# A change to a kernel

A Trainium2 kernel in raw Bass. Each change is traced through the code before it is run; then its result is given, and at the end why.

## The inputs

From the reference program:

~~~python
D_MODEL = 1024
BATCH = 1
SEQ = 2048
DEPTH = 1
CTX_LEN = 256
GRID_W = 64
D_MIX = D_MODEL
CHUNK = 128
EPS = 1e-6
RET_HEADS = 4
RET_WIDTH = D_MIX // 2
RET_DK = RET_WIDTH // RET_HEADS
RET_DV = RET_WIDTH // RET_HEADS
ROPE_BASE = 10000.0
SSD_WIDTH = D_MIX - RET_WIDTH
SSD_HEADDIM = 64
SSD_HEADS = SSD_WIDTH // SSD_HEADDIM
SSD_GROUPS = 2
SSD_HPG = SSD_HEADS // SSD_GROUPS
SSD_STATE = 128
SSD_CONV = 5
SSD_CONV_CH = SSD_WIDTH + 2 * SSD_GROUPS * SSD_STATE
D_PROJ = 4 * RET_WIDTH + SSD_WIDTH + SSD_CONV_CH + 2 * SSD_HEADS
MOE_GROUPS = 4
EXPERTS_PER_GROUP = 8
N_EXPERTS = MOE_GROUPS * EXPERTS_PER_GROUP
TOP_K = 2
D_EXPERT = D_MODEL // 2
MOE_BLOCK = 128
kernel_name = "hybrid_retention_ssd_hmoe_prefix_dit"
~~~

The reference program's inputs, by name, type and shape:

~~~text
x: float32 [1, 2048, 1024]
c: float32 [1, 1024]
ctx: float32 [1, 256, 1024]
c_ctx: float32 [1024]
w_mod: float32 [1, 1024, 6144]
b_mod: float32 [1, 6144]
norm_pre_mix: float32 [1, 1024]
norm_post_mix: float32 [1, 1024]
norm_pre_ffn: float32 [1, 1024]
norm_post_ffn: float32 [1, 1024]
w_in: float32 [1, 1024, 3600]
w_out: float32 [1, 1024, 1024]
ret_decay_f: float32 [1, 4]
ret_decay_b: float32 [1, 4]
ret_gn_w: float32 [1, 512]
ssd_conv_w: float32 [1, 5, 1024]
ssd_conv_b: float32 [1, 1024]
ssd_dt_bias_f: float32 [1, 8]
ssd_dt_bias_b: float32 [1, 8]
ssd_a_log_f: float32 [1, 8]
ssd_a_log_b: float32 [1, 8]
ssd_d: float32 [1, 8]
ssd_norm_w: float32 [1, 512]
moe_w_rg: float32 [1, 1024, 4]
moe_b_rg: float32 [1, 4]
moe_w_re: float32 [1, 4, 1024, 8]
moe_b_re: float32 [1, 4, 8]
moe_w_gate: float32 [1, 32, 1024, 512]
moe_w_up: float32 [1, 32, 1024, 512]
moe_w_down: float32 [1, 32, 512, 1024]
~~~

## The kernel

This version passes the check below. Parts that the changes do not touch are left out, as marked.

~~~python
from contextlib import ExitStack
import numpy as np
import concourse.bass as bass
from concourse import mybir
F32 = mybir.dt.float32
I32 = mybir.dt.int32
F32R = mybir.dt.float32r
U32 = mybir.dt.uint32
ALU = mybir.AluOpType
ACT = mybir.ActivationFunctionType
AX = mybir.AxisListType.X
P = 128
D = 1024
KD = D // P
SEQ = 2048
CTX = 256
NT = (SEQ + CTX) // P
NCT = CTX // P
NL = SEQ // P
# ... lines 20 to 30 left out
NE = 32
DE = 512
STRIDE = SEQ
SKIP = 1 << 20
IDS = 5
# ... lines 36 to 38 left out
    def __init__(self, sem, per=1, credit=0):
        self.sem, self.per, self.credit = sem, per, credit
    def at(self, turn, n=None):
        return turn * self.per + (self.credit + (self.per if n is None else n))
class Landing:
    def __init__(self, sems, dmas=1, credit=0):
        self.sems, self.dmas, self.credit = sems, dmas, credit
    def sem(self, slot):
        return self.sems[slot]
    def at(self, use):
        return use * (16 * self.dmas) + (16 * self.dmas + self.credit)
# ... lines 50 to 57 left out
    def counter(self, name, per=1, credit=0):
        return Counter(self.semaphore(name), per, credit)
# ... lines 60 to 65 left out
    def sb(self, name, shape, dt=F32, stack=None):
        return (stack or self.keep).enter_context(self.nc.sbuf_tensor(name, shape, dt))
    def ps(self, name, shape, stack):
        return stack.enter_context(self.nc.psum_tensor(name, shape, F32))
def pairs(eng, first, last):
    with eng.Fori(0, (last - first) // 2) as i:
        for s in range(2):
            yield i * 2 + (first + s), i, s
# ... lines 74 to 92 left out
def routing_globals_of(kit):
    return {
# ... lines 95 to 97 left out
        "slots": kit.sb("slots", [P, 2, NL], I32),
        "blocks": kit.sb("blocks", [1, NE], I32),
        "e_raw": kit.sb("e_w_whole", [P, 3, THIRD]),
    }
def tile_of(dram, t, lo=None, hi=None):
    v = dram[bass.ds(t, 1), :, :] if lo is None else dram[bass.ds(t, 1), :, lo:hi]
    return v.rearrange("o p f -> p (o f)")
def modulation(nc, kit, io, g, dram):
    NMOD = 4
    with ExitStack() as st:
# ... lines 108 to 127 left out
        row = kit.counter("mod_row", 1, credit=2)
# ... lines 129 to 132 left out
        def _(sp):
# ... lines 134 to 140 left out
            def load_mod(t):
                if t >= 2:
                    sp.wait_ge(row_acc.sem, row_acc.at(t - 2))
                    sp.wait_ge(row.sem, row.at(t - 2))
# ... lines 145 to 172 left out
        def _(pe):
            pe.sem_inc(row_acc.sem, row_acc.credit)
            pe.wait_ge(spread.sem, spread.at(0))
            for t, use, s in pairs(pe, 0, NMOD):
                pe.wait_ge(w_in.sem(s), w_in.at(use))
                pe.wait_ge(row.sem, row.at(t - 2))
# ... lines 179 to 181 left out
            pe.wait_ge(row.sem, row.at(NMOD - 1))
# ... lines 183 to 187 left out
        def _(dve):
            dve.sem_inc(row.sem, row.credit)
# ... lines 190 to 196 left out
            for t, splits in enumerate(((0,), (1, 2), (3,), ())):
                dve.wait_ge(row_acc.sem, row_acc.at(t))
                dve.wait_ge(w_in.sem(t % 2), w_in.at(t // 2))
                nc.vector.tensor_tensor(shift_scale[:, t * 512:(t + 1) * 512], acc[:, t % 2], bm[:, t % 2], ALU.add).then_inc(row.sem, 1)
# ... lines 201 to 203 left out
            dve.wait_ge(row.sem, row.at(NMOD - 1))
# ... lines 205 to 208 left out
            nc.vector.scalar_tensor_tensor(out=g["cols"][:, 1], in0=g["cols"][:, 1], scalar=1.0,
                                           in1=ncol[:, :, None].to_broadcast([P, KD, 2]), op0=ALU.add, op1=ALU.mult)
            low(4)
            low(5)
def rstd_root(nc, g, pool, eps_added, turn, n, out, ssq, count):
    w = out.shape[-1]
    nc.gpsimd.tensor_tensor(out, ssq, g["eps"][:, EPS_OF[count]:EPS_OF[count] + w], ALU.add).then_inc(eps_added.sem, 1)
    pool.wait_ge(eps_added.sem, eps_added.at(turn, n))
    return nc.gpsimd.tensor_tensor(out, out, g["neghalf"][:, 0:w], ALU.pow)
def projection(nc, kit, io, g, dram):
# ... lines 219 to 234 left out
    with ExitStack() as st:
# ... lines 236 to 252 left out
        x_in = kit.landing("x_in", 2)
# ... lines 254 to 259 left out
        wls = kit.counter("w_low_ready")
# ... lines 261 to 267 left out
        hTl = kit.counter("hT_low_ready", 2, credit=2)
# ... lines 269 to 294 left out
        def taken(p, o, ctx):
# ... lines 296 to 298 left out
        def _(sp):
            xsrc = io["x"].rearrange("o (t p) d -> (o t) p d", p=P)
            wsrc = io["w_in"].rearrange("o (k p) f -> p (o k) f", p=P)
            def load_x(t, pair):
                for j in range(2):
                    sp.wait_ge(xnorm.sem, xnorm.at(t - 1, j + 1))
                    src = io["ctx"][0, j * P:(j + 1) * P, :] if pair is None else tile_of(xsrc, pair * 2 + j)
                    sp.dma_start(xt[:, j], src).then_inc(x_in.sem(j), 16)
            def load_w(chunk):
                for n, (c, ks) in enumerate(PIECES):
                    if c != chunk:
                        continue
                    if n >= 2:
                        sp.wait_ge(wls.sem, wls.at(n - 2))
# ... lines 313 to 320 left out
            def store(p, turn, pair, ctx):
                if ctx and p:
                    sp.wait_ge(edve[p].sem, edve[p].at(turn, taken(p, 6, ctx)))
                    sp.wait_ge(eact[p].sem, eact[p].at(turn, taken(p, 8, ctx)))
# ... lines 325 to 327 left out
                if p:
                    sp.dma_start(dram["dt"][:, bass.ds(pair * (2 * P), 2 * P)], dt).then_inc(dt_out.sem(0), 16)
                    sp.dma_start(dram["ch"][:, :, bass.ds(pair * (2 * P), 2 * P)].rearrange("c p t -> p c t"), ch[:]).then_inc(ch_out.sem(0), 16)
                first = (0, 3 * 512)[p]
                lo, hi = (SKIPPED[p] * 256 if ctx else 0), (3 * 512, 2 * 512)[p]
                for j in range(2):
                    if lo < hi:
                        sp.dma_start(tile_of(dram["tok"], pair * 2 + j, first + lo, first + hi), tok[:, j, lo:hi]).then_inc(tok_out.sem(j), 16)
# ... lines 336 to 365 left out
        def _(pool):
            def roots(first, last):
                with pool.Fori(first, last) as t:
# ... lines 369 to 372 left out
            pool.dma_start(dram["ys"], io["x"].rearrange("o t d -> (o t) d")).then_inc(ys_init.sem(0), 16)
# ... lines 374 to 376 left out
        def _(act):
# ... lines 378 to 380 left out
            def square(t, j):
                act.wait_ge(x_in.sem(j), x_in.at(t))
                act.wait_ge(xTd.sem, xTd.at(t - 1, j + 1))
                nc.scalar.activation(xn[:, j], xt[:, j], ACT.Square, accum_out=stat[:, j, 0:1]).then_inc(ssq.sem, 1)
            def modulate(t, s, j, ctx):
                act.wait_ge(xTd.sem, xTd.at(t, j + 1))
                act.wait_ge(hTl.sem, hTl.at(t, j) if j else hTl.at(t - 1))
# ... lines 388 to 430 left out
        def _(pe):
# ... lines 432 to 445 left out
            def products(t, p, turn, s, ctx, o):
                c, j = OUTS[p][o]
                bank = acc[:, o % NB]
                if c in LAST:
                    pe.wait_ge(wls.sem, wls.at(LAST[c]))
# ... lines 451 to 467 left out
            def body(t, p, turn, s, ctx, following):
                pe.wait_ge(hTl.sem, hTl.at(t))
# ... lines 470 to 482 left out
        def _(dve):
# ... lines 484 to 487 left out
            dve.sem_inc(hTl.sem, hTl.credit)
# ... lines 489 to 491 left out
            def low_h(t, s, j):
                dve.wait_ge(hTh.sem, hTh.at(t, j + 1))
                part, high_ = (h[:, s, :, j * P:(j + 1) * P] for h in (hl, hh))
                nc.vector.tensor_tensor(part, hraw[:], high_.bitcast(F32), ALU.subtract).then_inc(hTl.sem, 1)
            def low(chunk):
                for n, (c, ks) in enumerate(PIECES):
                    if c == chunk:
                        whole, high_, low_ = piece(n)
                        dve.wait_ge(whs.sem, whs.at(n))
                        nc.vector.tensor_tensor(low_, whole, high_.bitcast(F32), ALU.subtract).then_inc(wls.sem, 1)
            def turned(t, turn, j, n, o):
# ... lines 503 to 515 left out
                nc.vector.tensor_tensor(to, to, ra[:], ALU.add).then_inc(edve[0].sem, 1)
# ... lines 517 to 538 left out
            def between():
                for c in LEAVES:
                    low(c)
                dve.wait_ge(wls.sem, wls.at(len(PIECES) - 1))
            turns(dve, body, between)
def convolution(nc, kit, io, g, dram):
    NMOD = 8
    W = CTX + SEQ + 8
    LAT = CTX + 4
    NS = NT * SH
    with ExitStack() as st:
# ... lines 550 to 571 left out
        rows = kit.ps("mod_rows", [P, 2, 512], st)
# ... lines 573 to 588 left out
        sums = kit.counter("dt_sums_ready")
# ... lines 590 to 592 left out
        def _(sp):
# ... lines 594 to 609 left out
            sp.dma_start(dtc[:], dram["dt"]).then_inc(raw_in.sem(0), 16)
            sp.wait_ge(padded.sem, padded.at(0))
            def load(t, use, s):
                sp.wait_ge(tap.sem, tap.at(t - 2 + 1, 0))
                src = tile_of(dram["ch"], t)
                sp.dma_start(u[:, s, 2:2 + CTX], src[:, 0:CTX]).then_inc(u_in.sem(s), 16)
                sp.dma_start(u[:, s, LAT + 2:LAT + 2 + SEQ], src[:, CTX:CTX + SEQ]).then_inc(u_in.sem(s), 16)
            def store(t, use, s):
                sp.wait_ge(silu.sem, silu.at(t))
                dst = tile_of(dram["u"], t)
                sp.dma_start(dst[:, 0:CTX], v[:, s, 2:2 + CTX]).then_inc(u_out.sem(s), 16)
                sp.dma_start(dst[:, CTX:CTX + SEQ], v[:, s, LAT + 2:LAT + 2 + SEQ]).then_inc(u_out.sem(s), 16)
            for s in range(2):
                src = tile_of(dram["ch"], s)
                sp.dma_start(u[:, s, 2:2 + CTX], src[:, 0:CTX]).then_inc(u_in.sem(s), 16)
                sp.dma_start(u[:, s, LAT + 2:LAT + 2 + SEQ], src[:, CTX:CTX + SEQ]).then_inc(u_in.sem(s), 16)
# ... lines 626 to 633 left out
        def _(pool):
# ... lines 635 to 648 left out
            done = 1
            for t in range(NMOD):
# ... lines 651 to 654 left out
                row, half = t // 2, slice(t % 2 * 512, (t % 2 + 1) * 512)
                part = g["mod"][:, row, half]
                nc.gpsimd.tensor_tensor(part, part, bm[:, t * 512:(t + 1) * 512], ALU.add).then_inc(gained.sem, 1)
                done += 1
                if row == 2:
                    pool.wait_ge(gained.sem, done)
                    nc.gpsimd.tensor_scalar(part, part, 1.0, None, ALU.add).then_inc(gained.sem, 1)
                    done += 1
                if row != 1:
                    pool.wait_ge(gained.sem, done)
                    nc.gpsimd.tensor_tensor(part, part, nrow[:, {0: 0, 2: 1, 3: 2}[row], half], ALU.mult).then_inc(gained.sem, 1)
                    done += 1
        @block.tensor
        def _(pe):
# ... lines 669 to 679 left out
            m.then_inc(sums.sem, 1)
            pe.wait_ge(spread.sem, spread.at(0))
            for t, use, s in pairs(pe, 0, NMOD):
                pe.wait_ge(wm_in.sem(s), wm_in.at(use))
                pe.wait_ge(mcopy.sem, mcopy.at(t - 2))
                for k in range(KD):
                    m = nc.tensor.matmul(rows[:, s], lat[:, k], wm[:, s, k], start=(k == 0), stop=(k == KD - 1))
                m.then_inc(mrow.sem, 1)
        @block.scalar
        def _(act):
# ... lines 690 to 699 left out
            act.wait_ge(sums.sem, sums.at(0))
# ... lines 701 to 712 left out
            with act.Fori(0, NCH // 2) as i:
                for s in range(2):
                    t = i * 2 + s
                    act.wait_ge(mrow.sem, mrow.at(t))
                    nc.scalar.activation(g["mod"][:].rearrange("p a b -> p (a b)")[:, bass.ds(t * 512, 512)], rows[:, s], ACT.Copy).then_inc(mcopy.sem, 1)
# ... lines 718 to 721 left out
        def _(dve):
# ... lines 723 to 730 left out
            step(nc.vector.tensor_tensor(y[:], acc[:, 0, 0:NT * 16].rearrange("p (t d h) -> p t d h", t=NT, d=2), bias[:].unsqueeze(1).to_broadcast([P, NT, 2, SH]), ALU.add))
            dve.wait_ge(dact.sem, 2)
            step(nc.vector.tensor_scalar(z[:], r[:], 2.0, None, ALU.add))
# ... lines 734 to 737 left out
            for k in range(6, 0, -1):
                step(nc.vector.scalar_tensor_tensor(out=r[:], in0=r[:], scalar=1.0 / (2 * k + 1), in1=raw[:], op0=ALU.add, op1=ALU.mult))
            step(nc.vector.scalar_tensor_tensor(out=r[:], in0=r[:], scalar=1.0, in1=z[:], op0=ALU.add, op1=ALU.mult))
# ... lines 741 to 744 left out
            nc.vector.scalar_tensor_tensor(out=dt[:], in0=r[:], scalar=2.0, in1=y[:], op0=ALU.mult, op1=ALU.add).then_inc(tabs.sem, 1)
# ... lines 746 to 754 left out
            for h in range(RH):
                last = nc.vector.scalar_tensor_tensor(out=g["DT"][:, h], in0=rel[:, 0], scalar=lg[:, 0, h:h + 1], in1=g["DT"][:, h], op0=ALU.mult, op1=ALU.add)
            step(last)
# ... lines 758 to 762 left out
            with dve.Fori(0, NCH // 2) as i:
                for s in range(2):
# ... lines 765 to 768 left out
                    for k in range(CONV):
                        wk = conv_w(cw, t, k)
                        if k == 0:
                            nc.vector.tensor_scalar(v[:, s, 2:2 + n], u[:, s, 0:n], wk, conv_w(cb, t, None), ALU.mult, ALU.add).then_inc(tap.sem, 1)
                        else:
                            dve.wait_ge(tap.sem, tap.at(t, k))
                            nc.vector.scalar_tensor_tensor(out=v[:, s, 2:2 + n], in0=u[:, s, k:k + n], scalar=wk, in1=v[:, s, 2:2 + n], op0=ALU.mult, op1=ALU.add).then_inc(tap.sem, 1)
def conv_w(w, t, k):
    if k is None:
        return w[:, bass.ds(t, 1)]
    return w[:, k, bass.ds(t, 1)]
def heads(v, n):
    return v.unsqueeze(2).to_broadcast([P, v.shape[1], n])
def tile_row(t4, t, k):
    return t4[:, bass.ds(t, 1), k, :].rearrange("p o h -> p (o h)")
def states(nc, kit, io, g, dram):
    TURNS = NT + NCT
    with ExitStack() as st:
# ... lines 787 to 791 left out
        sb = kit.sb("s_sb", [P, 2, 2, 512], stack=st)
# ... lines 793 to 818 left out
        def _(sp):
            def load(t, ring, use, s, tile, back, state, stored):
# ... lines 821 to 823 left out
                sp.dma_start(kv[:, n], tile_of(dram["tok"], tile, 512, 3 * 512)).then_inc(kv_in.sem(n), 16)
                sp.wait_ge(turned.sem, turned.at(t - 4))
                sp.dma_start(uc[:, n], dram["u"][0:6, :, bass.ds(tile * P, P)].rearrange("c p t -> p c t")).then_inc(u_in.sem(n), 16)
# ... lines 827 to 867 left out
        def _(act):
            act.sem_inc(bts.sem, bts.credit)
            def body(t, ring, use, s, tile, back, state, stored):
                if stored:
                    act.wait_ge(news.sem, news.at(t - 1))
                    act.dma_start(tile_of(dram["sb"], tile), state[:, s].rearrange("p a b -> p (a b)")).then_inc(s_out.sem(s), 16)
# ... lines 874 to 880 left out
        def _(dve):
            dve.sem_inc(xws.sem, xws.credit)
            dve.sem_inc(news.sem, news.credit)
            def body(t, ring, use, s, tile, back, state, stored):
# ... lines 885 to 897 left out
                for n in (1, 0):
                    nc.vector.tensor_tensor(state[:, 1 - s, n], sd[:, n], up[:, s, n], ALU.add).then_inc(news.sem, 1)
            turns(dve, body)
def mixing(nc, kit, io, g, dram):
    with ExitStack() as st:
        tok = kit.sb("m_tok", [P, 2, 5 * 512], stack=st)
        uc = kit.sb("m_u", [P, 2, NCH, P], stack=st)
        sb = kit.sb("m_sb", [P, 2, 2, 512], stack=st)
# ... lines 906 to 972 left out
        def _(sp):
# ... lines 974 to 981 left out
            def issue(t, use, s, tile):
                sp.dma_start(uc[:, s], dram["u"][:, :, bass.ds(tile * P, P)].rearrange("c p t -> p c t")).then_inc(u_in.sem(s), 16)
                sp.dma_start(tok[:, s], tile_of(dram["tok"], tile, 0, 5 * 512)).then_inc(tok_in.sem(s), 16)
                sp.dma_start(sb[:, s].rearrange("p a b -> p (a b)"), tile_of(dram["sb"], tile)).then_inc(sb_in.sem(s), 16)
# ... lines 986 to 1031 left out
        def _(pe):
# ... lines 1033 to 1044 left out
            def body(t, use, s):
# ... lines 1046 to 1083 left out
                if there(t + 1):
# ... lines 1085 to 1097 left out
                    for half in range(2):
                        for d in range(2):
                            m = nc.tensor.matmul(bank[:, 5 + half], g["tri"][:, 1 + 2 * d], dav[:, d, half * 512:(half + 1) * 512], start=(d == 0), stop=(d == 1))
# ... lines 1101 to 1103 left out
        def _(act):
            for x in (left, exps, ssq):
                act.sem_inc(x.sem, x.credit)
            def steps(t):
                act.wait_ge(gate.sem, gate.at(t - 1, 1))
                for h in range(SH):
                    m = nc.scalar.activation(G[:, h], g["tri"][:, 0], ACT.Identity,
                                             scale=g["dd"][:, bass.ds(t + NCT, 1), 0, h:h + 1].rearrange("p a b -> p (a b)"),
                                             bias=g["dd"][:, bass.ds(t + NCT, 1), 1, h:h + 1].rearrange("p a b -> p (a b)"))
                m.then_inc(spreads.sem, 1)
            def body(t, use, s):
# ... lines 1115 to 1134 left out
                if there(t):
                    act.wait_ge(ret_gated.sem, ret_gated.at(t))
                    act.wait_ge(yssdn.sem, yssdn.at(t))
                    act.dma_start(tile_of(dram["y"], t + NCT), yc[:, s]).then_inc(y_out.sem(s), 16)
# ... lines 1139 to 1142 left out
        def _(dve):
            for x in (qdec, xws, sTs, gate, news, yrs, ysum, yssdn):
                dve.sem_inc(x.sem, x.credit)
            def body(t, use, s):
                if there(t):
# ... lines 1148 to 1162 left out
                    nc.vector.tensor_tensor(g["sf"][:, 1 - s, 0], sd[:, 0], bank[:, 4], ALU.add).then_inc(news.sem, 1)
# ... lines 1164 to 1171 left out
                    nc.vector.tensor_tensor(g["sf"][:, 1 - s, 1], sd[:, 1], bank[:, 7], ALU.add).then_inc(news.sem, 1)
# ... lines 1173 to 1180 left out
                    nc.vector.tensor_tensor(t3[:], t3[:], bank[:, 1], ALU.add).then_inc(ysum.sem, 1)
                    dve.wait_ge(ysum.sem, ysum.at(t, 3))
                    dve.wait_ge(skip.sem, skip.at(t))
                    nc.vector.tensor_tensor(t2[:], t2[:], xd[:], ALU.add).then_inc(ysum.sem, 1)
                    dve.wait_ge(ysum.sem, ysum.at(t, 4))
                    nc.vector.tensor_tensor(t3[:], t3[:], t2[:], ALU.add).then_inc(ysum.sem, 1)
# ... lines 1187 to 1202 left out
def residual(nc, kit, io, g, dram):
    with ExitStack() as st:
# ... lines 1205 to 1216 left out
        x1 = kit.sb("r_x1", [P, 2, D], stack=st)
        h2 = kit.sb("r_h2", [P, 2, D], stack=st)
        pT = kit.ps("r_pT", [P, KD, P], st)
        py = kit.ps("r_py", [P, 2, 2, 512], st)
# ... lines 1221 to 1223 left out
        first = kit.sb("o_first_slot", [P, NE], stack=st)
        row = kit.sb("o_row", [P, NL], I32, stack=st)
        token = kit.sb("o_token", [P, NL, 2, IDS], I32, stack=st)
        row_f = kit.sb("o_row_number", [P, NL], stack=st)
        none = kit.sb("o_none", [P, NE * STRIDE // P // 4, IDS], I32, stack=st)
# ... lines 1229 to 1249 left out
        to = kit.sb("o_destinations", [P, 2, 2], stack=st)
# ... lines 1251 to 1253 left out
        nb = kit.sb("o_nb", [1, NE], I32, stack=st)
# ... lines 1255 to 1262 left out
        counted = kit.counter("o_counted")
# ... lines 1264 to 1270 left out
        x_in = kit.landing("r_x_in", 2)
# ... lines 1272 to 1275 left out
        wls = kit.counter("r_w_low_ready")
# ... lines 1277 to 1301 left out
        def _(sp):
# ... lines 1303 to 1305 left out
            def load_y(t, use, s):
                sp.dma_start(y[:, s], tile_of(dram["y"], t + NCT)).then_inc(y_in.sem(s), 16)
            def load_x(t, use, s):
                sp.dma_start(x[:, s], tile_of(io["x"].rearrange("o (t p) d -> (o t) p d", p=P), t)).then_inc(x_in.sem(s), 16)
# ... lines 1310 to 1313 left out
            sp.dma_start(row[:], io["tokens"]).then_inc(o_in.sem(0), 16)
# ... lines 1315 to 1320 left out
            for t in range(2, NL):
# ... lines 1322 to 1325 left out
                if t == 3:
                    sp.wait_ge(wls.sem, wls.at(KD - 1))
# ... lines 1328 to 1330 left out
        def _(pool):
            nc.gpsimd.memset(none[:, :, 0:3], SKIP).then_inc(zeroed.sem, 1)
            nc.gpsimd.memset(none[:, :, 3:IDS], 0).then_inc(zeroed.sem, 1)
# ... lines 1334 to 1337 left out
            for part in dram["ids"].rearrange("(q p n) o -> q p (n o)", q=4, p=P):
                pool.dma_start(part, none[:].rearrange("p n o -> p (n o)")).then_inc(ids_init.sem(0), 16)
            pool.wait_ge(o_in.sem(0), o_in.at(0))
            for n in range(NG):
                nc.gpsimd.tensor_scalar(first[:, n * EPG:(n + 1) * EPG], iota[:], float(STRIDE), float(n * EPG * STRIDE), ALU.mult, ALU.add).then_inc(ruled.sem, 1)
            for k in range(2):
                nc.gpsimd.tensor_scalar(token[:, :, k, 0], row[:], 0, None, ALU.add).then_inc(ruled.sem, 1)
            nc.gpsimd.tensor_copy(row_f[:], row[:]).then_inc(ruled.sem, 1)
            def body(t, use, s):
# ... lines 1347 to 1349 left out
                if there(t - 4):
# ... lines 1351 to 1355 left out
                    for k in range(2):
                        pool.indirect_dma_start(dram["ids"], bass.IndirectOffsetOnAxis(ap=g["slots"][:, k, r:r + 1], axis=0), token[:, r, k], None).then_inc(ids_out.sem(0), 16)
# ... lines 1358 to 1363 left out
        def _(pe):
            for x_ in (hTt, lgp):
                pe.sem_inc(x_.sem, x_.credit)
            ident = g["ident"][:, :]
            def body(t, use, s):
# ... lines 1369 to 1377 left out
                if there(t):
# ... lines 1379 to 1382 left out
                    for k in range(KD):
                        pe.wait_ge(wls.sem, wls.at(k))
# ... lines 1385 to 1389 left out
                if there(t - 1):
# ... lines 1391 to 1395 left out
                    for k in range(KD):
                        m = nc.tensor.transpose(pT[:, k], h2[:, 1 - s, k * P:(k + 1) * P], ident)
# ... lines 1398 to 1419 left out
        def _(act):
            def body(t, use, s):
# ... lines 1422 to 1428 left out
                if there(t - 1):
                    act.wait_ge(x1s.sem, x1s.at(t - 1))
                    nc.scalar.activation(sq[:], x1[:, 1 - s], ACT.Square, accum_out=ss[:, 1:2]).then_inc(ssq_x.sem, 1)
                    act.dma_start(tile_of(dram["x1"], t - 1), x1[:, 1 - s]).then_inc(x1_out.sem(1 - s), 16)
# ... lines 1433 to 1447 left out
                if there(t - 1):
# ... lines 1449 to 1451 left out
                    act.dma_start(tile_of(dram["h2"].rearrange("(t p) d -> t p d", p=P), t - 1), h2[:, 1 - s]).then_inc(h2_out.sem(1 - s), 16)
# ... lines 1453 to 1457 left out
        def _(dve):
            dve.sem_inc(lgs.sem, lgs.credit)
            V = nc.vector
            done = [0]
            def link(ins):
                done[0] += 1
                ins.then_inc(step.sem, 1)
                dve.wait_ge(step.sem, done[0])
            def choose(r):
# ... lines 1467 to 1474 left out
                V.tensor_tensor(l8[:, s, 0:NG], pl[:, 0:NG], br[:, 0:NG], ALU.add).then_inc(lgs.sem, 1)
                V.tensor_tensor(le[:].rearrange("p a b -> p (a b)"), pl[:, NG:NG + NE], br[:, NG:NG + NE], ALU.add).then_inc(lgs.sem, 1)
# ... lines 1477 to 1483 left out
                link(V.tensor_reduce(s8[:], w32[:].rearrange("p g e -> p e g"), AX, ALU.add))
# ... lines 1485 to 1494 left out
                link(V.tensor_tensor(both[:, s], oh[:, s, 0], oh[:, s, 1], ALU.add))
            def place(r):
# ... lines 1497 to 1500 left out
                link(V.scalar_tensor_tensor(out=dn[:], in0=ex[:, s], scalar=1.0, in1=den[:, s], op0=ALU.add, op1=ALU.mult))
# ... lines 1502 to 1504 left out
                for k in range(2):
                    V.scalar_tensor_tensor(out=to[:, k, 0:1], in0=fl[:, s, 1 - k:2 - k], scalar=float(SKIP), in1=row_f[:, r:r + 1], op0=ALU.mult, op1=ALU.add)
                    m = V.scalar_tensor_tensor(out=to[:, k, 1:2], in0=fl[:, s, k:k + 1], scalar=float(SKIP), in1=row_f[:, r:r + 1], op0=ALU.mult, op1=ALU.add)
# ... lines 1508 to 1515 left out
                link(V.tensor_tensor(summed[:], summed[:], both[:, s], ALU.add))
                link(V.tensor_tensor(rank[:], pr[:, 0:NE], first[:], ALU.add))
                link(V.tensor_tensor(wr2[:], oh[:, s], rank[:].unsqueeze(1).to_broadcast([P, 2, NE]), ALU.mult))
                link(V.tensor_reduce(sl[:], wr2[:], AX, ALU.add))
                link(V.tensor_copy(g["slots"][:, :, r], sl[:]))
                if r == NL - 1:
                    link(V.tensor_scalar(nb[:], pr[0:1, NE:2 * NE], 1.0, float(P - 1), ALU.max, ALU.add))
                    link(V.tensor_single_scalar(g["blocks"][:], nb[:], 7, ALU.arith_shift_right))
            def body(t, use, s):
                if there(t + 1):
                    dve.wait_ge(yTh.sem, yTh.at(t + 1))
                    nc.vector.tensor_tensor(yT[:, 1 - s, 1], pT[:], yT[:, 1 - s, 0].bitcast(F32), ALU.subtract).then_inc(yTl.sem, 1)
                if isinstance(t, int) and t == -1:
                    for k in range(KD + 1):
                        if k < KD:
                            nc.vector.tensor_scalar(w[:, k], w[:, k], g["wn"][:, k:k + 1], None, ALU.mult).then_inc(wsc.sem, 1)
                        if k:
                            dve.wait_ge(whs.sem, whs.at(k - 1))
                            nc.vector.tensor_tensor(wl[:, k - 1], w[:, k - 1], wh[:, k - 1].bitcast(F32), ALU.subtract).then_inc(wls.sem, 1)
                if there(t - 1):
                    dve.wait_ge(rstd_x.sem, rstd_x.at(t - 1))
                    dve.wait_ge(h2_out.sem(1 - s), h2_out.at(use + (s - 2)))
                    dve.wait_ge(hTt.sem, hTt.at(t - 3)) if there(t - 3) else None
                    nc.vector.scalar_tensor_tensor(out=h2[:, 1 - s], in0=x1[:, 1 - s], scalar=ss[:, 3:4], in1=g["mod"][:, 2], op0=ALU.mult, op1=ALU.mult).then_inc(h2m.sem, 1)
                    dve.wait_ge(h2m.sem, h2m.at(t - 1))
                    nc.vector.tensor_tensor(h2[:, 1 - s], h2[:, 1 - s], g["mod"][:, 1], ALU.add).then_inc(h2s.sem, 1)
                if there(t):
                    dve.wait_ge(rstd_y.sem, rstd_y.at(t))
                    if there(t - 1):
                        dve.wait_ge(x1s.sem, x1s.at(t - 1))
                    nc.vector.scalar_tensor_tensor(out=yn[:], in0=py[:, s].rearrange("p a b -> p (a b)"), scalar=ss[:, 2:3], in1=g["mod"][:, 0], op0=ALU.mult, op1=ALU.mult).then_inc(yns.sem, 1)
                    dve.wait_ge(yns.sem, yns.at(t))
                    dve.wait_ge(x_in.sem(s), x_in.at(use))
                    dve.wait_ge(x1_out.sem(s), x1_out.at(use - 1))
                    if there(t - 2):
                        dve.wait_ge(h2m.sem, h2m.at(t - 2))
                    nc.vector.tensor_tensor(x1[:, s], yn[:], x[:, s], ALU.add).then_inc(x1s.sem, 1)
                if there(t - 2):
                    choose(t - 2)
                if there(t - 3):
                    place(t - 3)
            turns(dve, body)
THIRD = KD * DE
def load_third(eng, io, raw, e, third, landed):
    for n, src in enumerate(("moe_w_gate", "moe_w_up")):
        if third < 2:
            to = raw[:, third].rearrange("p (k n f) -> p k n f", k=KD, n=2)[:, :, n]
            eng.dma_start(to, io[src][0, bass.ds(e, 1), :, third * 256:(third + 1) * 256].rearrange("o (k p) f -> p (o k) f", p=P)).then_inc(landed, 16)
        else:
            to = raw[:, third, n * THIRD // 2:(n + 1) * THIRD // 2].rearrange("p (k f) -> p k f", k=2)
            eng.dma_start(to, io["moe_w_down"][0, bass.ds(e, 1), n * 256:(n + 1) * 256].rearrange("o (k p) f -> p (o k) f", p=P)).then_inc(landed, 16)
def experts(nc, kit, io, g, dram):
    MAXB = NL
    HALF = THIRD // 2
    with ExitStack() as st:
        raw = g["e_raw"]
# ... lines 1572 to 1578 stand in the diff
        hid = kit.sb("e_hid", [P, DE], stack=st)
        hT = kit.sb("e_hT", [P, 2, DE // P, P], F32R, stack=st)
        partner = kit.sb("e_partner", [P, D], stack=st)
        v = kit.sb("e_sum", [P, D], stack=st)
        x1 = g["mod"][:, 0]
        sq = g["mod"][:, 1]
        z = g["mod"][:, 2]
        ss = kit.sb("e_ss", [P, 2], stack=st)
        pX = kit.ps("e_pX", [P, KD, P], st)
        pG = kit.ps("e_pG", [P, 2, 2, 256], st)
        pH = kit.ps("e_pH", [P, 2, 4, P], st)
        pY = kit.ps("e_pY", [P, 2, 512], st)
        w_in = g["e_w_in"]
        ids_in = kit.landing("e_ids_in")
        x_in = kit.landing("e_x_in")
        first_out = kit.landing("e_first_rows_out")
# ... lines 1595 to 1603 stand in the diff
        xTs = kit.counter("e_xT_high_ready", 1, credit=1)
# ... lines 1605 to 1611 stand in the diff
        prodY = kit.counter("e_down", 1, credit=1)
        sums = kit.counter("e_summed", 1, credit=2)
# ... lines 1614 to 1620 stand in the diff
        def over_blocks(eng, body, enter=None):
            count = eng.alloc_register("e_block")
            eng.reg_mov(count, 0)
            at = eng.alloc_register("e_row")
            left = eng.alloc_register("e_blocks_left")
            def one(following):
                body(eng.snap(count, min_val=0, max_val=2 * NE), eng.snap(at, min_val=0, max_val=NE * STRIDE - P), following)
                eng.reg_add(count, count, 1)
                eng.reg_add(at, at, P)
            def expert(e, following):
                blocks = eng.value_load(g["blocks"][0:1, bass.ds(e, 1)], min_val=1, max_val=MAXB)
                eng.reg_mov(at, e * STRIDE)
                if enter:
                    enter(e)
                if following is None:
                    with eng.Fori(0, blocks) as j:
                        one(None)
                else:
                    eng.reg_mov(left, blocks)
                    with eng.If_ne(left, 1):
                        with eng.Fori(1, blocks) as j:
                            one(None)
                    one(following)
            with eng.Fori(0, NE - 1) as e:
                expert(e, e + 1)
            expert(NE - 1, None)
            return count
        @block.sync
        def _(sp):
            with sp.Fori(1, NE) as e:
                for third in range(3):
                    sp.wait_ge(wls.sem, wls.at(e - 1, 2 * third + 2))
                    load_third(sp, io, raw, e, third, w_in.sem(third))
        @block.gpsimd
# ... lines 1655 to 1727 stand in the diff
        def _(pe):
            for x_ in (xTt, prodG, hTt, prodY):
                pe.sem_inc(x_.sem, x_.credit)
            ident = g["ident"][:, :]
            def turn_x(b):
                pe.wait_ge(x_in.sem(0), x_in.at(b))
                pe.wait_ge(xTl.sem, xTl.at(b - 1))
                for k in range(KD):
                    m = nc.tensor.transpose(pX[:, k], xb[:, k * P:(k + 1) * P], ident)
                m.then_inc(xTt.sem, 1)
            def turn_h(b, half):
                pe.wait_ge(hids.sem, hids.at(b, half + 1))
                pe.wait_ge(hTl.sem, hTl.at(b - 1, half + 1))
                for c in range(2):
                    m = nc.tensor.transpose(pH[:, half, c], hid[:, (2 * half + c) * P:(2 * half + c + 1) * P], ident)
                m.then_inc(hTt.sem, 1)
            def body(b, row, following, e=None):
                for half in range(2):
                    pe.wait_ge(hids.sem, hids.at(b - 1, half + 1))
                    pe.wait_ge(xTs.sem, xTs.at(b))
                    pe.wait_ge(wls.sem, wls.at(expert_of[0], 2 * half + 2))
                    for k in range(KD):
                        w = slice(k * 512, (k + 1) * 512)
                        nc.tensor.matmul(pG[:, half], xT[:, 0, k], wh[:, half, w], start=(k == 0), stop=False)
                        nc.tensor.matmul(pG[:, half], xT[:, 0, k], wl[:, half, w], start=False, stop=False)
                    pe.wait_ge(xTl.sem, xTl.at(b))
                    for k in range(KD):
                        m = nc.tensor.matmul(pG[:, half], xT[:, 1, k], wh[:, half, k * 512:(k + 1) * 512], start=False, stop=(k == KD - 1))
                    m.then_inc(prodG.sem, 1)
                turn_h(b, 0)
                turn_x(b + 1)
                turn_h(b, 1)
                pe.wait_ge(sums.sem, sums.at(b - 1))
                pe.wait_ge(wls.sem, wls.at(expert_of[0], 6))
                for k in range(DE // P):
                    for part, with_ in ((0, wh), (0, wl), (1, wh)):
                        if k % 2 == 0:
                            part_ready = hTl if part else hTs
                            pe.wait_ge(part_ready.sem, part_ready.at(b, k // 2 + 1))
                        for n in range(2):
                            c0 = k * D + n * 512
                            m = nc.tensor.matmul(pY[:, n], hT[:, part, k], with_[:, 2, c0:c0 + 512], start=(k == 0 and part == 0 and with_ is wh),
                                                 stop=(k == DE // P - 1 and part == 1))
                m.then_inc(prodY.sem, 1)
            expert_of = [None]
            def enter(e):
                expert_of[0] = e
            turn_x(0)
            over_blocks(pe, body, enter)
        @block.scalar
        def _(act):
            for x_ in (xTs, sgs, hTs, ssq):
                act.sem_inc(x_.sem, x_.credit)
            def xT_copy(b):
                act.wait_ge(xTt.sem, xTt.at(b))
                act.wait_ge(prodG.sem, prodG.at(b - 1))
                nc.scalar.activation(xT[:, 0], pX[:], ACT.Copy).then_inc(xTs.sem, 1)
            def high(e, third):
                act.wait_ge(w_in.sem(third), w_in.at(e))
                for n in range(2):
                    part = slice(n * HALF, (n + 1) * HALF)
                    nc.scalar.activation(wh[:, third, part], raw[:, third, part], ACT.Copy).then_inc(whs.sem, 1)
            def body(b, row, following):
                for half in range(2):
                    act.wait_ge(prodG.sem, prodG.at(b, half + 1))
                    nc.scalar.activation(sg[:, half], pG[:, half, 0], ACT.Silu).then_inc(sgs.sem, 1)
                    if following is not None and half == 0:
                        high(following, 0)
                for half in range(2):
                    act.wait_ge(hTt.sem, hTt.at(b, half + 1))
                    act.wait_ge(prodY.sem, prodY.at(b - 1))
                    nc.scalar.activation(hT[:, 0, 2 * half:2 * half + 2], pH[:, half, 0:2], ACT.Copy).then_inc(hTs.sem, 1)
                    if half == 0:
                        xT_copy(b + 1)
                if following is not None:
                    high(following, 1)
                act.wait_ge(prodY.sem, prodY.at(b))
                if following is not None:
                    high(following, 2)
                act.wait_ge(sums.sem, sums.at(b))
                nc.scalar.activation(sq, v[:], ACT.Square, accum_out=ss[:, 0:1]).then_inc(ssq.sem, 1)
            high(0, 0)
            high(0, 1)
            xT_copy(0)
            high(0, 2)
# ... lines 1813 to 1819 stand in the diff
                nc.vector.tensor_tensor(xT[:, 1], pX[:], xT[:, 0].bitcast(F32), ALU.subtract).then_inc(xTl.sem, 1)
            def low(e, third):
                for n in range(2):
                    part = slice(n * HALF, (n + 1) * HALF)
                    dve.wait_ge(whs.sem, whs.at(e, 2 * third + n + 1))
                    nc.vector.tensor_tensor(wl[:, third, part], raw[:, third, part], wh[:, third, part].bitcast(F32), ALU.subtract).then_inc(wls.sem, 1)
            def body(b, row, following):
# ... lines 1827 to 1836 stand in the diff
                    if half == 0:
                        xT_low(b + 1)
# ... lines 1839 to 1856 stand in the diff
    g = globals_of(kit)
    def scratch(name, shape):
        return nc.dram_tensor(name, shape, F32).ap()
    dram = {
        "tok": scratch("by_token", (NT, P, NTOK)),
        "dt": scratch("steps_by_channel", (32, NT * P)),
        "ch": scratch("by_channel", (NCH, P, NT * P)),
        "u": scratch("convolved", (NCH, P, NT * P)),
        "sb": scratch("backward_states", (NT, P, D)),
        "y": scratch("mixed", (NT, P, D)),
        "x1": scratch("after_mixing", (NL, P, D)),
        "h2": scratch("second_norm", (SEQ, D)),
        "ids": nc.dram_tensor("tokens_sorted", (NE * STRIDE, IDS), I32).ap(),
        "ys": scratch("first_rows", (SEQ, D)),
    }
    first_only = ExitStack()
    for part in ("w_high", "w_low"):
        g[part] = kit.sb(part, [P, 4, KD, 512], F32R, stack=first_only)
    for stage in (modulation, projection, convolution, states, mixing, residual, experts):
        if stage is convolution:
            first_only.close()
            g.update(routing_globals_of(kit))
            mixing_only = ExitStack()
            g.update(mixing_globals_of(kit, mixing_only))
        if stage is mixing:
            g["w_out"] = g["e_raw"][:, 0:2].rearrange("p a b -> p (a b)").rearrange("p (k n) -> p k n", k=KD)
        if stage is residual:
            mixing_only.close()
            kit.retire()
            g["e_w_in"] = kit.landing("e_w_in", 3, dmas=2)
        stage(nc, kit, io, g, dram)
    kit.keep.close()
_INS = ['x', 'c', 'ctx', 'c_ctx', 'w_mod', 'b_mod', 'norm_pre_mix', 'norm_post_mix', 'norm_pre_ffn',
        'norm_post_ffn', 'w_in', 'w_out', 'ret_decay_f', 'ret_decay_b', 'ret_gn_w', 'ssd_conv_w',
        'ssd_conv_b', 'ssd_dt_bias_f', 'ssd_dt_bias_b', 'ssd_a_log_f', 'ssd_a_log_b', 'ssd_d',
        'ssd_norm_w', 'moe_w_rg', 'moe_b_rg', 'moe_w_re', 'moe_b_re', 'moe_w_gate', 'moe_w_up', 'moe_w_down']
_OUTS = [((1, SEQ, D), 'float32')]
def constants():
    f = np.float32
    quarter = P // 4
    freq = 10000.0 ** (-np.arange(quarter) / quarter)
    t = np.arange(SEQ)
    ang = np.stack([(t // 64)[:, None] * freq, (t % 64)[:, None] * freq], 1)
    cos = np.repeat(np.cos(ang)[:, :, None], 2, 2).reshape(SEQ, P)
    sin = np.stack([-np.sin(ang), np.sin(ang)], 2).reshape(SEQ, P)
# ... lines 1902 to 1934 left out
~~~

## The check

Each version is built for the chip and then run in the instruction-level simulator with its race detector on. The run must end, and the outputs must be finite and agree with the reference within bounds. A version can fail by a data race, a semaphore race, a deadlock, NaN or inf, wrong values, a read of memory that it has not written, or a refusal by the build. The simulator fills memory that was never written with NaN and refuses most reads of bytes that still belong to an earlier tile.

## Change 1, to the kernel above

~~~diff
--- before.py
+++ after.py
@@ -1572,7 +1572,10 @@
         wh = kit.sb("e_w_high", [P, 3, THIRD], F32R, stack=st)
         wl = kit.sb("e_w_low", [P, 3, THIRD], F32R, stack=st)
         ids = kit.sb("e_ids", [P, IDS], I32, stack=st)
-        held = kit.sb("e_rows_held", [P, 2, IDS], I32, stack=st)
+        held = kit.sb("e_rows_held", [P, IDS], I32, stack=st)
+        first = kit.sb("e_first_row", [P, 1], I32, stack=st)
+        second = kit.sb("e_second_row", [P, 3], I32, stack=st)
+        done_row = kit.sb("e_done_row", [P, 1], I32, stack=st)
         xb = kit.sb("e_x", [P, D], stack=st)
         xT = kit.sb("e_xT", [P, 2, KD, P], F32R, stack=st)
         sg = kit.sb("e_sg", [P, 2, 256], stack=st)
@@ -1595,9 +1598,11 @@
         partner_in = kit.landing("e_partner_in")
         x1_in = kit.landing("e_x1_in")
         out = kit.landing("e_out")
-        held_on = kit.counter("e_rows_held_on")
-        taken = kit.counter("e_rows_taken")
-        none = kit.counter("e_rows_none", 7)
+        held_on = kit.counter("e_rows_held_on", 1, credit=1)
+        first_on = kit.counter("e_first_row_on", 1, credit=1)
+        done_on = kit.counter("e_done_row_on", 1, credit=1)
+        second_on = kit.counter("e_second_row_on", 1, credit=1)
+        none = kit.counter("e_rows_none", 11)
         whs = kit.counter("e_w_high_ready", 6)
         wls = kit.counter("e_w_low_ready", 6, credit=6)
         xTt = kit.counter("e_x_transposed", 1, credit=1)
@@ -1605,7 +1610,7 @@
         xTl = kit.counter("e_xT_low_ready", 1, credit=1)
         prodG = kit.counter("e_gate_up", 2, credit=2)
         sgs = kit.counter("e_silu", 2, credit=2)
-        hids = kit.counter("e_hidden", 2, credit=4)
+        hids = kit.counter("e_hidden", 2, credit=2)
         hTt = kit.counter("e_hidden_transposed", 2, credit=2)
         hTs = kit.counter("e_hT_high_ready", 2, credit=2)
         hTl = kit.counter("e_hT_low_ready", 2, credit=2)
@@ -1614,7 +1619,7 @@
         ssq = kit.counter("e_ssq", 1, credit=2)
         eps_added = kit.counter("e_eps_added")
         rstd = kit.counter("e_rstd")
-        zs = kit.counter("e_scaled", 1, credit=2)
+        zs = kit.counter("e_scaled", 1, credit=3)
         done = kit.counter("e_x1_added")
         junk = kit.counter("e_paused")
         block = st.enter_context(nc.Block())
@@ -1655,73 +1660,69 @@
         def _(pool):
             def rows(at, k):
                 return bass.IndirectOffsetOnAxis(ap=at[:, k:k + 1], axis=0)
-            nc.gpsimd.memset(ids[:], SKIP).then_inc(none.sem, 1)
-            nc.gpsimd.memset(held[:], SKIP).then_inc(none.sem, 1)
-            for t in (xb, v, z, partner):
-                nc.gpsimd.memset(t[:], 0.0).then_inc(none.sem, 1)
+            for at in (ids, held, first, second, done_row):
+                nc.gpsimd.memset(at[:], SKIP).then_inc(none.sem, 1)
+            for t in (xb[:], v[:], z, partner[:], x1):
+                nc.gpsimd.memset(t, 0.0).then_inc(none.sem, 1)
             nc.gpsimd.memset(ss[:], 1.0).then_inc(none.sem, 1)
             pool.wait_ge(none.sem, none.at(0))
             x1_rows = dram["x1"].rearrange("t p d -> (t p) d")
             out_rows = io["out0"].rearrange("o t d -> (o t) d")
-            pool.indirect_dma_start(partner[:], None, dram["ys"], rows(held[:, 0], 2), bounds_check=SEQ - 1, oob_is_err=False).then_inc(partner_in.sem(0), 16)
-            pool.indirect_dma_start(out_rows, rows(held[:, 1], 2), z, None, bounds_check=SEQ - 1, oob_is_err=False).then_inc(out.sem(0), 16)
-            def advance(b):
-                pool.wait_ge(hids.sem, hids.at(b - 2))
+            def load_ids(b, row):
+                pool.wait_ge(held_on.sem, held_on.at(b - 1))
                 pool.sem_inc(junk.sem, 1)
-                pool.wait_ge(partner_in.sem(0), partner_in.at(b))
+                pool.dma_start(ids[:], dram["ids"][bass.ds(row, P), :]).then_inc(ids_in.sem(0), 16)
+            def complete(b):
+                pool.wait_ge(x1_in.sem(0), b * 16 + 16)
                 pool.sem_inc(junk.sem, 1)
-                pool.wait_ge(out.sem(0), out.at(b))
+                pool.wait_ge(zs.sem, zs.at(b - 3))
                 pool.sem_inc(junk.sem, 1)
-                nc.gpsimd.tensor_copy(held[:, 1], held[:, 0]).then_inc(held_on.sem, 1)
-                pool.wait_ge(held_on.sem, held_on.at(b))
+                nc.gpsimd.tensor_tensor(z, z, x1, ALU.add).then_inc(done.sem, 1)
+                pool.wait_ge(done.sem, done.at(b))
                 pool.sem_inc(junk.sem, 1)
-                nc.gpsimd.tensor_copy(held[:, 0], ids[:]).then_inc(taken.sem, 1)
-                pool.wait_ge(taken.sem, taken.at(b))
+                pool.indirect_dma_start(out_rows, rows(done_row, 0), z, None, bounds_check=SEQ - 1, oob_is_err=False).then_inc(out.sem(0), 16)
+            def gather_x1():
+                pool.indirect_dma_start(x1, None, x1_rows, rows(second, 0), bounds_check=SEQ - 1, oob_is_err=False).then_inc(x1_in.sem(0), 16)
+            def gather_x(b):
+                pool.wait_ge(xTt.sem, xTt.at(b - 1))
                 pool.sem_inc(junk.sem, 1)
-            def finish(b, last=False):
-                pool.indirect_dma_start(x1, None, x1_rows, rows(held[:, 1], 2), bounds_check=SEQ - 1, oob_is_err=False).then_inc(x1_in.sem(0), 16)
-                pool.wait_ge(sums.sem, sums.at(b - 2))
-                pool.sem_inc(junk.sem, 1)
-                if not last:
-                    pool.indirect_dma_start(dram["ys"], rows(held[:, 1], 1), v[:], None, bounds_check=SEQ - 1, oob_is_err=False).then_inc(first_out.sem(0), 16)
+                pool.indirect_dma_start(xb[:], None, dram["h2"], rows(ids, 0), bounds_check=SEQ - 1, oob_is_err=False).then_inc(x_in.sem(0), 16)
+            def root(b):
                 pool.wait_ge(ssq.sem, ssq.at(b - 2))
                 pool.sem_inc(junk.sem, 1)
                 nc.gpsimd.tensor_tensor(ss[:, 1:2], ss[:, 0:1], g["eps"][:, EPS_OF[D]:EPS_OF[D] + 1], ALU.add).then_inc(eps_added.sem, 1)
                 pool.wait_ge(eps_added.sem, eps_added.at(b))
                 pool.sem_inc(junk.sem, 1)
                 nc.gpsimd.tensor_tensor(ss[:, 1:2], ss[:, 1:2], g["neghalf"][:, 0:1], ALU.pow).then_inc(rstd.sem, 1)
-                if not last:
-                    pool.wait_ge(first_out.sem(0), first_out.at(b))
-                    pool.sem_inc(junk.sem, 1)
-                    pool.indirect_dma_start(partner[:], None, dram["ys"], rows(held[:, 0], 2), bounds_check=SEQ - 1, oob_is_err=False).then_inc(partner_in.sem(0), 16)
-                pool.wait_ge(x1_in.sem(0), x1_in.at(b))
+            def hand_on(b):
+                pool.wait_ge(sums.sem, sums.at(b - 2))
                 pool.sem_inc(junk.sem, 1)
-                pool.wait_ge(zs.sem, zs.at(b - 2))
+                pool.indirect_dma_start(dram["ys"], rows(first, 0), v[:], None, bounds_check=SEQ - 1, oob_is_err=False).then_inc(first_out.sem(0), 16)
+                root(b)
+                pool.wait_ge(first_out.sem(0), first_out.at(b))
                 pool.sem_inc(junk.sem, 1)
-                nc.gpsimd.tensor_tensor(z, z, x1, ALU.add).then_inc(done.sem, 1)
-                pool.wait_ge(done.sem, done.at(b))
+                pool.wait_ge(second_on.sem, second_on.at(b - 1))
                 pool.sem_inc(junk.sem, 1)
-                pool.indirect_dma_start(out_rows, rows(held[:, 1], 2), z, None, bounds_check=SEQ - 1, oob_is_err=False).then_inc(out.sem(0), 16)
-            def gather():
-                pool.indirect_dma_start(xb[:], None, dram["h2"], rows(ids, 0), bounds_check=SEQ - 1, oob_is_err=False).then_inc(x_in.sem(0), 16)
+                pool.indirect_dma_start(partner[:], None, dram["ys"], rows(second, 0), bounds_check=SEQ - 1, oob_is_err=False).then_inc(partner_in.sem(0), 16)
             def load(b, row, following):
-                advance(b)
-                pool.wait_ge(xTt.sem, xTt.at(b - 1))
-                pool.sem_inc(junk.sem, 1)
-                pool.dma_start(ids[:], dram["ids"][bass.ds(row, P), :]).then_inc(ids_in.sem(0), 16)
+                load_ids(b, row)
+                complete(b)
+                gather_x1()
                 pool.wait_ge(ids_in.sem(0), ids_in.at(b))
                 pool.sem_inc(junk.sem, 1)
-                gather()
-                finish(b)
+                gather_x(b)
+                hand_on(b)
+            gather_x1()
             count = over_blocks(pool, load)
             b = pool.snap(count, min_val=0, max_val=2 * NE)
-            advance(b)
-            pool.wait_ge(xTt.sem, xTt.at(b - 1))
-            pool.sem_inc(junk.sem, 1)
-            gather()
-            finish(b)
-            advance(b + 1)
-            finish(b + 1, True)
+            complete(b)
+            gather_x1()
+            gather_x(b)
+            hand_on(b)
+            complete(b + 1)
+            gather_x1()
+            root(b + 1)
+            complete(b + 2)
             pool.wait_ge(out.sem(0), out.at(b + 2))
             pool.sem_inc(junk.sem, 1)
         @block.tensor
@@ -1813,7 +1814,7 @@
             over_blocks(act, body)
         @block.vector
         def _(dve):
-            for x_ in (xTl, hids, hTl, sums, zs, wls):
+            for x_ in (xTl, hids, hTl, sums, zs, held_on, first_on, second_on, done_on, wls):
                 dve.sem_inc(x_.sem, x_.credit)
             def xT_low(b):
                 dve.wait_ge(xTs.sem, xTs.at(b))
@@ -1827,10 +1828,14 @@
                 for half in range(2):
                     dve.wait_ge(sgs.sem, sgs.at(b, half + 1))
                     dve.wait_ge(hTt.sem, hTt.at(b - 1, half + 1))
-                    dve.wait_ge(taken.sem, taken.at(b + 1))
-                    nc.vector.scalar_tensor_tensor(out=hid[:, half * 256:(half + 1) * 256], in0=sg[:, half], scalar=held[:, 0, 3:4].bitcast(F32), in1=pG[:, half, 1], op0=ALU.mult, op1=ALU.mult).then_inc(hids.sem, 1)
+                    if half == 0:
+                        dve.wait_ge(held_on.sem, held_on.at(b))
+                    nc.vector.scalar_tensor_tensor(out=hid[:, half * 256:(half + 1) * 256], in0=sg[:, half], scalar=held[:, 3:4].bitcast(F32), in1=pG[:, half, 1], op0=ALU.mult, op1=ALU.mult).then_inc(hids.sem, 1)
                     if following is not None and half == 0:
                         low(following, 0)
+                dve.wait_ge(first_out.sem(0), first_out.at(b + 1))
+                nc.vector.tensor_copy(first[:], held[:, 1:2]).then_inc(first_on.sem, 1)
+                hold(b + 1)
                 for half in range(2):
                     dve.wait_ge(hTs.sem, hTs.at(b, half + 1))
                     nc.vector.tensor_tensor(hT[:, 1, 2 * half:2 * half + 2], pH[:, half, 0:2], hT[:, 0, 2 * half:2 * half + 2].bitcast(F32), ALU.subtract).then_inc(hTl.sem, 1)
@@ -1839,18 +1844,34 @@
                 if following is not None:
                     low(following, 1)
                 dve.wait_ge(prodY.sem, prodY.at(b))
-                dve.wait_ge(taken.sem, taken.at(b + 2))
-                dve.wait_ge(partner_in.sem(0), partner_in.at(b + 2))
-                nc.vector.scalar_tensor_tensor(out=v[:], in0=partner[:], scalar=held[:, 1, 4:5].bitcast(F32), in1=pY[:].rearrange("p a b -> p (a b)"), op0=ALU.mult, op1=ALU.add).then_inc(sums.sem, 1)
+                dve.wait_ge(partner_in.sem(0), partner_in.at(b + 1))
+                dve.wait_ge(second_on.sem, second_on.at(b))
+                nc.vector.scalar_tensor_tensor(out=v[:], in0=partner[:], scalar=second[:, 2:3].bitcast(F32), in1=pY[:].rearrange("p a b -> p (a b)"), op0=ALU.mult, op1=ALU.add).then_inc(sums.sem, 1)
                 if following is not None:
                     low(following, 2)
                 dve.wait_ge(rstd.sem, rstd.at(b + 2))
                 dve.wait_ge(out.sem(0), out.at(b + 2))
+                nc.vector.tensor_copy(done_row[:], second[:, 0:1]).then_inc(done_on.sem, 1)
                 nc.vector.scalar_tensor_tensor(out=z, in0=v[:], scalar=ss[:, 1:2], in1=g["mod"][:, 3], op0=ALU.mult, op1=ALU.mult).then_inc(zs.sem, 1)
+                take_second(b + 1)
+            def hold(b):
+                dve.wait_ge(x_in.sem(0), x_in.at(b))
+                dve.wait_ge(hids.sem, hids.at(b - 1))
+                dve.wait_ge(first_on.sem, first_on.at(b - 1))
+                dve.wait_ge(second_on.sem, second_on.at(b - 1))
+                nc.vector.tensor_copy(held[:], ids[:]).then_inc(held_on.sem, 1)
+            def take_second(b):
+                dve.wait_ge(held_on.sem, held_on.at(b))
+                dve.wait_ge(done_on.sem, done_on.at(b - 1))
+                dve.wait_ge(x1_in.sem(0), b * 16 + 48)
+                nc.vector.tensor_copy(second[:], held[:, 2:5]).then_inc(second_on.sem, 1)
             low(0, 0)
             low(0, 1)
             xT_low(0)
+            hold(0)
             low(0, 2)
+            dve.wait_ge(partner_in.sem(0), partner_in.at(0))
+            take_second(0)
             over_blocks(dve, body)
 def program(nc, io):
     kit = Kit(nc)
~~~

### Trace

Step 1. The hunks in order.
- Tiles: `held` shrinks from [P, 2, IDS] to [P, IDS]. New tiles are `first` [P, 1], `second` [P, 3] and `done_row` [P, 1]. Bytes per partition go from 40 to 20+4+12+4 = 40.
- Counters: `held_on`, `first_on`, `done_on` and `second_on` have credit 1. `taken` goes. `none` counts 11.
- Credits: `hids` goes 4 to 2, `zs` 2 to 3.
- Pool: `advance` and `finish` become `load_ids`, `complete`, `gather_x1`, `gather_x`, `root`, `hand_on`, with a new tail.
- Vector: `held` is now filled there by `hold`. `first`, `second` and `done_row` are copied there.

Step 2. Setup counts. Memsets: five index tiles, five data tiles, `ss`, so 11 = `none.at(0)`. `dve.sem_inc` covers all four new counters, `hids` and `zs`. The waits on `hids.at(b - 1, half + 1)` by PE at b=0 need 1 and 2, and the credit is 2. `turn_h(0, half)` needs 3 and 4, the first two real products. All meet.

Step 3. Columns. The old code used column 1 for the `ys` scatter, 2 for partner/x1/out, 3 and 4 as scalars. `first` takes `held[:, 1:2]`. `second` takes 2:5, so `second[:, 0]` is column 2 and `second[:, 2:3]` column 4. `done_row` copies column 2. Do int32 copies on VectorE spoil float bits in columns 3 and 4? The Trainium skill's VectorE page recommends reinterpreting data as INT32 for a copy with the same bytes, so a same-dtype copy keeps them.

Step 4. First trips on Pool; one Landing use is 16.
- The leading `gather_x1()` gives x1_in 16.
- load(0): held_on.at(-1)=1, credit. complete(0): x1_in 16, zs.at(-3)=1, out to 16. gather_x1 gives 32. gather_x: xTt.at(-1)=1, credit. hand_on(0): sums.at(-2)=1, ssq.at(-2)=1, second_on.at(-1)=1, partner_in 16.
- Vector: hold(0) needs x_in 16 and gives held_on 2. Then partner_in 16, and take_second(0) needs x1_in 48, the third gather.
- load(1): held_on.at(0)=2 is met. complete(1) needs x1_in 32 and zs 2, met. gather_x1 gives 48, which releases take_second(0), so second_on 2. hand_on(1) needs sums.at(-1)=2 (credit) and second_on.at(0)=2.

No cycle at the start.

Step 5. Middle trip, body(b).
- `first_out.at(b + 1)` needs hand_on(b+1), which needs sums.at(b-1): earlier body.
- hold(b+1) needs x_in.at(b+1), issued in load(b+1) before hand_on(b+1).
- `partner_in.at(b + 1)` needs hand_on(b+1), which waits second_on.at(b), given at the end of body(b-1).
- `rstd.at(b + 2)` needs root(b+2) in load(b+2), after complete(b+2) waiting zs.at(b-1), and ssq.at(b).
- `out.at(b + 2)` needs that same complete(b+2).
- take_second(b+1) needs x1_in 16(b+1)+48, the gather of load(b+2), issued before root(b+2). hand_on(b+2) waits second_on.at(b+1) only after root(b+2).

The cycle looked for between Pool's second_on and the Vector engine's rstd does not form, since `root(b)` precedes the second_on wait.

Step 6. Which block does each turn serve? hand_on(b+2) scatters v of block b through `first` of block b; hand_on(b+1) scatters b-1 and then gathers the partner for b. So b-1 lands, by `first_out.at(b)`, before b reads. The x1 gather of load(b+2) serves block b, and complete(b+3), with zs.at(b), adds it. Pairing is consistent.

Step 7. Overwrites.
- `ids`: load_ids(b) waits for hold(b-1), which waited x_in.at(b-1), so the gather's offsets are free.
- `held`: hold waits hids, first_on and second_on of the previous block.
- `first`: first_out.at(b+1) covers its last reader.
- `second`: partner by the sums wait (at block 0 by the explicit `partner_in.at(0)`), x1 by the b*16+48 wait.
- `done_row`, `z`: out.at(b+2).
- `v`: ACT's read is covered by rstd.at(b+2) via ssq.at(b), and the scatter of b by first_out.at(b+2) before sums(b+1).
- `ss[:, 1:2]`: root(b+3) waits ssq.at(b+1), which follows sums(b+1), issued after z(b) on Vector's FIFO.

`done_row` is published through zs, the next instruction on that FIFO queue.

Step 8. Tail with N blocks. x1 gathers: 1 + N + 2 = N+3. complete(N+2) needs 16(N+2)+16 and take_second(N) 16N+48: equal to N+3 gathers. Outs: N+3, and the last wait is out.at(N+2) = 16(N+3). gather_x(N) re-reads old `ids`, feeding x_in.at(N) for turn_x(N) and hold(N). root(N+1) gives rstd N+2 = rstd.at(N+1). Block N-1's first rows are not scattered, as before, since no later block reads them.

Step 9. The credited startup. The old `advance(b)` waited `out.at(b)` and `partner_in.at(b)` outright. Now complete(1) rewrites `z` with only the credit zs 2; does anything order it after out(0), which reads `z`? No explicit wait on `out` comes before it. The same holds for complete(2), for out(0..2) against each other, and for hand_on(1)'s `ys` scatter against the partner gather of hand_on(0).

Step 10. What these transfers touch. All use index SKIP with `bounds_check=SEQ - 1`, so no row is in range and no DRAM row moves. For `z`, complete(1) waits x1_in 32 from a gather issued after out(0) on the same queue. The Trainium skill's DMA page says a later descriptor's completion guarantees that an earlier one on that queue and engine finished reading, and that all 16 engines post on SWDGE. Both writes are of zeros. So the bytes are safe by those rules. Whether the detector credits queue order or an empty scatter is not shown. In `residual`, two `ids` scatters go out in a row in the printed `for k` loop, which at least fits a detector that looks at real rows.

Step 11. Weighing. Counts, pairing, tail and steady-state overwrites close. The riskiest access is Pool's `z` add in complete(1) and complete(2) against the earlier empty out scatter. It is closed by `pool.wait_ge(x1_in.sem(0), b * 16 + 16)` under the queue rule and by the out-of-range rows, not by a wait on `out`. The forecast is a pass, with a data race there as the main alternative.

Verdict before the run: it passes the check (chance of passing: 60 in 100).

### Result

The version passed the check. It also gave the right result on a Trainium2 chip.

## Why change 1 passed

A near version failed with a data race:

~~~text
RaceCondition: Single-core race (core 0)
WRITE(e_second_row) without proper synchronization with prior op READ(e_second_row) that updates e_partner_in0 to 16, but this WRITE only waited on e_partner_in0 >= 0 since its last clear or decrement (1 increments before that are not counted).
Prior Instruction I-10108 :  PL DMACopy out=[dt.float32@e_partner_set:[[1024, 128], [1, 1024]]] in=[dt.float32@first_rows_set:[[1024, 2048], [1, 1024]], dt.int32@e_second_row_set:[[3, 128], [1, 1]], R[Pool_val_2047_10106]] queue=qPoolDynamic mode=Copy oob_is_err=False cce_op=AluOpType.bypass single_packet=False ant_dge_precooked=False  update:S[e_partner_in0]+=16
[cut]
~~~

From that version to this one (the hunks that bear on the fault; 3 others are left out):

~~~diff
--- before.py
+++ after.py
@@ -1850,13 +1852,17 @@
                 dve.wait_ge(rstd.sem, rstd.at(b + 2))
                 dve.wait_ge(out.sem(0), out.at(b + 2))
-                nc.vector.tensor_copy(done_row[:], second[:, 0:1])
+                nc.vector.tensor_copy(done_row[:], second[:, 0:1]).then_inc(done_on.sem, 1)
                 nc.vector.scalar_tensor_tensor(out=z, in0=v[:], scalar=ss[:, 1:2], in1=g["mod"][:, 3], op0=ALU.mult, op1=ALU.mult).then_inc(zs.sem, 1)
                 take_second(b + 1)
             def hold(b):
                 dve.wait_ge(x_in.sem(0), x_in.at(b))
+                dve.wait_ge(hids.sem, hids.at(b - 1))
+                dve.wait_ge(first_on.sem, first_on.at(b - 1))
+                dve.wait_ge(second_on.sem, second_on.at(b - 1))
                 nc.vector.tensor_copy(held[:], ids[:]).then_inc(held_on.sem, 1)
             def take_second(b):
                 dve.wait_ge(held_on.sem, held_on.at(b))
-                dve.wait_ge(x1_in.sem(0), b * 16 + 32)
+                dve.wait_ge(done_on.sem, done_on.at(b - 1))
+                dve.wait_ge(x1_in.sem(0), b * 16 + 48)
                 nc.vector.tensor_copy(second[:], held[:, 2:5]).then_inc(second_on.sem, 1)
             low(0, 0)
@@ -1865,4 +1871,5 @@
             hold(0)
             low(0, 2)
+            dve.wait_ge(partner_in.sem(0), partner_in.at(0))
             take_second(0)
             over_blocks(dve, body)
~~~

The easiest break is the first overwrite of `second`. `hand_on(0)` issues the partner gather that reads its row numbers from `second`, and that gather takes `partner_in` to 16. `take_second(0)` then writes `second`.

For later blocks, `body(b)` waits `partner_in.at(b + 1)` before `take_second(b + 1)`. Block 0 has no earlier body, so `dve.wait_ge(partner_in.sem(0), partner_in.at(0))`, value 16, supplies the missing order.

The near version lacked that line, and its message fits: a WRITE of `e_second_row` had waited only for `e_partner_in0 >= 0` against the READ that brings it to 16. The writer is likely `take_second(0)`; the message prints only the reader's instruction. Its `x1_in` wait there, `b * 16 + 32`, is met, if that version issues in the order printed here, by the x1 gather of load(0), which comes before `hand_on(0)`.

With `b * 16 + 48`, block b waits for gather b+3, the one in load(b+1), which still needs the old `second`. Whether 48 alone would satisfy the checker is not run.

The deciding rule comes from the message: the write must be ordered after the completion of the DMA that reads the bytes. The Trainium skill's DMA page likewise names the completion semaphore as the ordering a kernel author has. The chip run also gave the right result.

The trace in hindsight. The forecast was right. Step 7 decided it: "partner by the sums wait (at block 0 by the explicit `partner_in.at(0)`), x1 by the b*16+48 wait" names both guards, neither of which the near version had. Recounted, three labels slip and no conclusion changes. Step 2 counts `held_on` among four new counters, but it existed before, without credit, so three are new. In step 6 the wait inside `hand_on(b+1)` is `first_out.at(b + 1)`; `first_out.at(b)` is the earlier scatter. Step 7's "sums wait" is the `partner_in.at(b + 1)` wait ahead of the sum.

Step 11 nevertheless ranked the startup `z` add as the riskiest access, not `second`; that choice and the 60 rested on a guess about how the detector treats queue order and empty scatters. The pass settles that the detector accepts `complete(1)` and `complete(2)` as written. Which of step 10's two grounds it accepts, queue order or out-of-range rows, stays unsettled.

To carry over. When a buffer of DMA row offsets is refilled by another engine, check the first refill, made before the loop: a wait inside the previous trip's body does not cover it, so that write must itself be ordered after the completion of every DMA that reads the old offsets, here by waits on those DMAs' semaphores, `partner_in` and `x1_in`.
